# A change to a kernel

A Trainium2 kernel in Tile. Each change is traced through the code before it is run; then its result is given, and at the end why.

## The inputs

From the reference program:

~~~python
D_MODEL = 1024
BATCH = 1
SEQ = 256
DEPTH = 2
N_HEADS = 8
N_KV_HEADS = 2
HEAD_DIM = 64
ATTN_WIDTH = N_HEADS * HEAD_DIM
KV_WIDTH = N_KV_HEADS * HEAD_DIM
WINDOW = 128
ROT_DIM = HEAD_DIM // 4
ROPE_THETA = 500000.0
HGRN_HEADS = 4
HGRN_HEAD_DIM = 128
HGRN_WIDTH = HGRN_HEADS * HGRN_HEAD_DIM
CHUNK = 64
NORM_EPS = 1e-6
MASK_VALUE = -1e30
SPLITS = (ATTN_WIDTH, KV_WIDTH, KV_WIDTH, ATTN_WIDTH,
          HGRN_WIDTH, HGRN_WIDTH, HGRN_WIDTH, HGRN_WIDTH,
          D_MODEL, D_MODEL)
IN_WIDTH = 2 * ATTN_WIDTH + 2 * KV_WIDTH + 4 * HGRN_WIDTH + 2 * D_MODEL
DEPTH_2 = 1
N_ATT_HEADS = 8
ATT_WIDTH = N_ATT_HEADS * HEAD_DIM
Q_BLOCK = 128
CONV_WIDTH = 512
CONV_K = 3
N_GROUPS = 4
EXPERTS_PER_GROUP = 4
N_EXPERTS = N_GROUPS * EXPERTS_PER_GROUP
TOP_K_IN_GROUP = 2
D_EXPERT = 256
PLE_DIM = 256
EPS = 1e-6
NEG_INF = -1e30
PROJ_SIZES = (ATT_WIDTH, ATT_WIDTH, ATT_WIDTH, N_ATT_HEADS,
              CONV_WIDTH, CONV_WIDTH, CONV_WIDTH, D_MODEL, D_MODEL)
def setup_inputs(seed=0):
    out = dict(first_inputs(seed))
    for name, value in second_inputs(seed + 1).items():
        if name != "x":
            out[name + "_2"] = value
    return out
def setup_inputs(seed=0):
    import zlib
    import numpy as np
    out = dict(_drawn_inputs(seed))
    spreads = {}
    factors = {'attn_sinks': 8.0,
     'lb_logits': 6.515,
     'q_norm_g_2': 3.968,
     'k_norm_g_2': 4.785,
     'b_rg_2': 3.176,
     'b_re_2': 21.435,
     'ple_norm_g_2': 6.364}
    for name, (base, spread) in spreads.items():
        noise = np.random.default_rng([zlib.crc32(name.encode()), seed]).standard_normal(out[name].shape)
        drawn = base * np.exp(spread * noise) if base else spread * noise
        out[name] = __import__('jax').numpy.asarray(drawn.astype(out[name].dtype))
    for name, factor in factors.items():
        out[name] = (out[name] * factor).astype(out[name].dtype)
    return out
~~~

## The kernel

This version passes the check below. Parts that the changes do not touch are left out, as marked.

~~~python
from contextlib import ExitStack, contextmanager
from collections import deque
import numpy as np
import concourse.bass as bass
import concourse.tile as tile
from concourse import mybir
F32 = mybir.dt.float32
F32R = mybir.dt.float32r
I32 = mybir.dt.int32
AF = mybir.ActivationFunctionType
OP = mybir.AluOpType
AX = mybir.AxisListType
PSUM = bass.MemoryType.PSUM
SEQ = 256
DM = 1024
KT = DM // 128
EPS = 1e-6
NEG = -1e30
LEVELS = (1, 2, 4, 8, 16, 32)
# ... lines 20 to 25 stand in the diff
    a, b = i[:, None], i[None, :]
    cols, at = [], {}
    def put(name, arr):
        arr = np.asarray(arr, np.float32).reshape(128, -1)
        at[name] = (sum(c.shape[1] for c in cols), arr.shape[1])
        cols.append(arr)
    put("ident", a == b)
    put("ustrict", a < b)
    put("uincl", a <= b)
    put("zeros", np.zeros((128, 128)))
# ... lines 36 to 43 stand in the diff
    n_keep = sum(c.shape[1] for c in cols)
    put("masks", np.stack([(a // (2 * w) == b // (2 * w)) & (a % (2 * w) < w) & (b % (2 * w) >= w)
                           for w in LEVELS], 1))
    return np.concatenate(cols, 1), at, n_keep
class Weights:
    def __init__(self):
        self.parts, self.units, self.off = [], [], 0
    def add(self, tag, arr):
        arr = np.ascontiguousarray(arr).reshape(128, -1)
        self.units.append((tag, self.off, arr.shape[1]))
        self.parts.append(arr.reshape(-1))
        self.off += arr.size
    def rows(self, tag, m):
        k, n = m.shape
        per = min(2048 // n, k // 128)
        m = m.reshape(k // (128 * per), per, 128, n).transpose(0, 2, 1, 3)
        for u in m:
            self.add(tag, u)
# ... lines 62 to 67 left out
def lay_out(w_in, w_up_attn, w_up_hgrn, w_out, w_in_2, w_out_att_2, w_out_conv_2, w_o_2,
            w_gate_2, w_up_2, w_down_2, w_pg_2, w_ple_2):
    ws = Weights()
    for l in range(2):
# ... lines 72 to 80 left out
        ws.cols("uph", w_up_hgrn[l])
        ws.cols("ga", w[:, 3328:4352])
        ws.cols("upa", w_up_attn[l].reshape(2, 4, 64, DM).transpose(1, 0, 2, 3).reshape(512, DM))
        for c in range(2):
            ws.rows("out", w_out[l][:, c * 512:(c + 1) * 512])
    w = w_in_2[0]
    ws.rows("q", w[:, 0:512])
    ws.rows("k", w[:, 512:1024])
    for c in range(2):
        ws.add("v", w[:, 1024 + 260 * c:1284 + 260 * c].reshape(KT, 128, 260).transpose(1, 0, 2))
    ws.cols("cc", w[:, 2056:2568])
    ws.cols("cu", w[:, 2568:3080])
    ws.cols("cb", w[:, 1544:2056])
    ws.cols("gb", w[:, 4104:5128])
    ws.cols("uph", w_out_conv_2[0])
    ws.cols("ga", w[:, 3080:4104])
    ws.cols("upa", w_out_att_2[0])
# ... lines 98 to 108 stand in the diff
class Ctx:
    pass
@contextmanager
def ahead(g, n):
    tc = g.tc
    tc.cur_priority -= n
    g.off += n
    yield
    g.off -= n
    tc.cur_priority += n
def build(tc, h, units, at, n_keep, out):
    nc = tc.nc
    es = ExitStack()
    with es:
        g = Ctx()
        g.nc, g.tc, g.h, g.at = nc, tc, h, at
        g.off = 0
        g.wp = es.enter_context(tc.tile_pool(name="weights", bufs=1))
        g.keep = es.enter_context(tc.tile_pool(name="keep", bufs=1))
        g.acc = es.enter_context(tc.tile_pool(name="acc", bufs=4, space=PSUM))
        g.sm = es.enter_context(tc.tile_pool(name="sm", bufs=4, space=PSUM))
        g.units = units
# ... lines 131 to 133 left out
        with tc.tile_pool(name="first", bufs=1) as pool:
            g.p = pool
            last = second_mix(g, *first_block(g))
        with tc.tile_pool(name="moe", bufs=1, reuse_waits="tile") as pool:
            g.p = pool
            ple_out(g, out, moe(g, last))
def bcast(ap, n=128):
    return bass.AP(tensor=ap.tensor, offset=ap.offset, ap=[[0, n]] + [list(x) for x in ap.ap])
class Stream:
    RAW = 3
    def __init__(self, g):
        self.g = g
        self.loaded = self.split = self.taken = 0
        self.raw, self.half = {}, {}
        self.n = 2 * len(g.units)
        self.done = set()
        self.low = 0
# ... lines 151 to 163 stand in the diff
            else:
                for c in range(2):
                    s = slice(c * w // 2, (c + 1) * w // 2)
                    g.nc.sync.dma_start(out=t[:, s], in_=src[:, s])
            self.raw[self.loaded] = t
            self.loaded += 1
    def prepare(self, upto):
        g = self.g
        while self.split < min(upto, self.limit, self.low + self.bufs):
            i = self.split
            u, s = divmod(i, 2)
            self.load(u + self.RAW)
            w = g.units[u][2] // 2
            raw = self.raw[u][:, s * w:(s + 1) * w]
            hi = t4(g, "whi", F32R, (128, 1040))
            lo = t4(g, "wlo", F32R, (128, 1040))
            with ahead(g, -10), ExitStack() as es:
                for ins in self.behind:
                    es.enter_context(g.tc.issue_after(ins))
                a = g.nc.scalar.copy(hi[:, :w], raw)
                b = g.nc.vector.tensor_sub(lo[:, :w], raw, hi[:, :w].bitcast(F32))
            self.last = a, b
            self.half[i] = (hi, lo, w)
            if s:
                del self.raw[u]
            self.split += 1
    def pump(self):
        if self.split < self.low + self.bufs - self.slack:
            self.prepare(self.split + 1)
    def take(self, tag, n):
        i = self.taken
        assert self.g.units[i // 2][0] == tag, (tag, self.g.units[i // 2])
        self.taken += 1
        self.prepare(i + 1)
        hi, lo, w = self.half[i]
        v = lambda t: t[:, :w].rearrange("p (k c) -> p k c", c=n)
        return i, v(hi), v(lo)
    def free(self, i):
        self.done.add(i)
        del self.half[i]
        while self.low in self.done:
            self.low += 1
# ... lines 206 to 214 left out
    def __init__(self, hi, lo, have=()):
        self.hi, self.lo, self.have = hi, lo, set(have)
class Filler:
# ... lines 218 to 237 left out
    def until(self, gen):
        while gen in self.q:
            before = len(self.q)
# ... lines 241 to 244 left out
def mm3(g, out, wl, wr, first, last):
    nc = g.nc
    (ah, al), (bh, bl) = wl, wr
    nc.tensor.matmul(out, ah, bh, start=first, stop=False)
    nc.tensor.matmul(out, ah, bl, start=False, stop=False)
    nc.tensor.matmul(out, al, bh, start=False, stop=last)
def rows_job(g, specs, act, n, nk=KT, per=None, tile_first=False):
    hT, lT = act.hi, act.lo
    per = per or max(1, min(1024 // n, nk // 2))
    nh = nk // per
    def part(t, ps, j, hi, lo):
        s = slice(t * 128, (t + 1) * 128)
        for k in range(per):
            kk = j * per + k
            mm3(g, ps[:, :n], (hT[:, kk, s], lT[:, kk, s]), (hi[:, k], lo[:, k]), kk == 0, kk == nk - 1)
    if tile_first:
        held = {}
        for t in range(2):
            for tag, evac in specs:
                ps = g.acc.tile([128, 512], F32, tag="acc", name="acc")
# ... lines 265 to 277 left out
    else:
        for tag, evac in specs:
            while len(act.have) < 2:
                yield WAIT
            ps = [g.acc.tile([128, 512], F32, tag="acc", name="acc") for _ in range(2)]
            for jj in range(0, nh, 2):
                held = {}
# ... lines 285 to 296 left out
def cols_job(g, tag, act, ncol, evac, nk=KT):
# ... lines 298 to 301 left out
    hT, lT = act.hi, act.lo
    for c in range(ncol // 128):
        if c % 2 == 0:
            ps = g.acc.tile([128, 2, 256], F32, tag="acc", name="acc")
# ... lines 306 to 320 left out
def start(g, n_keep):
    nc, h = g.nc, g.h
    g.st = Stream(g)
# ... lines 324 to 329 left out
    def c(name, n=0):
        o, k = g.at[name]
        return g.const[:, o:o + (n or k)]
    g.c = c
    g.half = g.keep.tile([128, 8], F32, name="half")
# ... lines 335 to 339 left out
    ps = g.sm.tile([128, 512], F32, tag="s", name="warm")
    for i in range(n):
        g.nc.tensor.matmul(ps[:, 0:256], g.zero[:, 0:128], g.zero, start=True, stop=True)
def rsqrt_mean(g, out, ss, n, scale=1.0, eps=EPS):
# ... lines 344 to 346 left out
class MeanRoot:
    def __init__(self, g, x, scr, scale=1.0):
        self.g, self.x, self.scr, self.scale = g, x, scr, scale
        self.ss = g.p.tile([128, 2], F32, tag="ss", name="ss", bufs=2)
# ... lines 351 to 354 left out
        g, ss = self.g, self.ss
        r = g.p.tile([128, 1], F32, tag="rs", name="rs", bufs=2)
# ... lines 357 to 359 left out
def norm_scale(g, x, wb, h, r, behind=None):
# ... lines 361 to 369 left out
    ss = g.p.tile([128, 2], F32, tag="ss2", name="ss2")
# ... lines 371 to 378 left out
    for _ in range(2):
# ... lines 380 to 387 left out
def split_to(g, hi, lo, src):
    return g.nc.scalar.copy(hi, src), g.nc.vector.tensor_sub(lo, src, hi.bitcast(F32))
# ... lines 390 to 393 left out
        ps = g.sm.tile([128, 4, 128], F32, tag="s", name="tr")
        for k in range(4):
            nc.tensor.transpose(ps[:, k], src[:, (b + k) * 128:(b + k + 1) * 128], g.c("ident"))
        last = split_to(g, dst.hi[:, b:b + 4, s], dst.lo[:, b:b + 4, s], ps)
# ... lines 398 to 419 left out
        last = rest(0, False)
# ... lines 421 to 429 left out
        last = rest(t, True)
    return last
def load_row(g, tag, src, n=DM):
    t = g.p.tile([128, n], F32, tag=tag, name=tag, bufs=g.nwb if tag == "wb" else 1)
# ... lines 434 to 447 left out
    pos = k.tile([128, 2], I32, name="pos")
    nc.sync.dma_start(out=pos, in_=h["positions"][0].rearrange("(t p) -> p t", p=128))
    freq = k.tile([128, 8], F32, name="freq")
    half = np.arange(8, dtype=np.float32)
# ... lines 452 to 475 left out
    return g.p.tile(list(shape), dt, tag="t2", name=name, bufs=g.nt2)
def t4(g, name, dt=F32, shape=(128, 4, 256)):
    return g.mid.tile(list(shape), dt, tag="t4", name=name, bufs=g.nt4)
# ... lines 479 to 483 left out
def t8(g, name, dt=F32, shape=(128, 8, 256)):
    return g.mid.tile(list(shape), dt, tag="t8", name=name, bufs=4)
def silu2(g, out, x, scr):
    g.nc.scalar.activation(scr, x, AF.Tanh, scale=0.5)
# ... lines 488 to 491 left out
    wb = load_row(g, "wb", h["norm_w"][0])
    nc.sync.dma_start(out=g.x[1], in_=h["x"][0, 128:256, :])
    last = None
    for l in range(2):
        last = first_layer(g, l, wb, last)
        wb = load_row(g, "wb", h["norm_w"][1] if l == 0 else h["final_norm_w"])
# ... lines 498 to 514 left out
    both = Pair(g, "lb")
    ps = g.sm.tile([128, 4, 128], F32, tag="s", name="lbp")
    for a in range(4):
        nc.tensor.matmul(ps[:, a], g.c("ident")[0:4, a:a + 1].to_broadcast([4, 128]), g.lbr, start=True, stop=True)
    ps = ps.rearrange("p a d -> p (a d)")
# ... lines 520 to 524 left out
    hT = Act(t8(g, "hTh", F32R), t8(g, "hTl", F32R))
# ... lines 526 to 586 left out
    g.st.bufs, g.st.slack = 6, 1
    bT.hi, bT.lo = t4(g, "bTh", F32R), t4(g, "bTl", F32R)
# ... lines 589 to 592 left out
    aT = attention(g, l, qk, va, zT, jz)
    g.st.bufs, g.st.slack = 8, 0
# ... lines 595 to 602 left out
        g.nc.vector.scalar_tensor_tensor(s, s, 1.0, ps, op0=OP.add, op1=OP.mult)
# ... lines 604 to 609 left out
        nc.vector.scalar_tensor_tensor(s, s, 1.0, ps, op0=OP.add, op1=OP.mult)
        nc.vector.tensor_add(m, m, s)
        hi, lo = (x[:, 2 * c:2 * c + 2] for x in (g.mT.hi, g.mT.lo))
        nc.scalar.activation(hi, m, AF.Copy, scale=0.5)
        nc.vector.scalar_tensor_tensor(lo, m, 0.5, hi.bitcast(F32), op0=OP.mult, op1=OP.subtract)
# ... lines 615 to 618 left out
    hT, lT = g.mT.hi, g.mT.lo
    for c, ts in order:
        ps = {t: g.acc.tile([128, 512], F32, tag="acc", name="acc") for t in ts}
# ... lines 622 to 638 left out
    held = {}
    g.st.bufs, g.st.slack = 9, 0
    g.fl.all()
    if mixed:
        first, last = [(0, (0, 1)), (1, (0,))], [(1, (1,))]
    else:
        first, last = [(0, (0,)), (1, (0,))], [(0, (1,)), (1, (1,))]
# ... lines 646 to 653 left out
    for src, dst, name in ((f, F, "fTp"), (kin, K, "kTp")):
# ... lines 655 to 657 left out
                nc.tensor.transpose(ps[:, a], src[t][:, a * 128:(a + 1) * 128], g.c("ident"))
# ... lines 659 to 662 left out
        ts = slice(t * 128, (t + 1) * 128)
        ps = g.sm.tile([128, 4, 128], F32, tag="s", name="sc")
        for a in range(4):
            nc.tensor.matmul(ps[:, a], K[:, a, ts], qh[:, a, ts], start=True, stop=True)
        nc.vector.tensor_mul(A[:, 4 * t:4 * t + 4], ps, g.c("ident").unsqueeze(1).to_broadcast([128, 4, 128]))
# ... lines 668 to 670 left out
    t_all, at = t2(g, "T"), 0
    T2 = t2(g, "T2", shape=(128, 4, 128))
    for i, w in enumerate(LEVELS):
        ps = g.sm.tile([128, 8, 64], F32, tag="s", name="sc")
# ... lines 675 to 697 left out
    ps = g.sm.tile([128, 8, 64], F32, tag="s", name="sc")
# ... lines 699 to 705 left out
    ps = g.sm.tile([128, 4, 128], F32, tag="s", name="kdp")
    for a in range(4):
        nc.tensor.transpose(ps[:, a], K[:, a, 0:128], g.c("ident"))
# ... lines 709 to 712 left out
    ps = g.sm.tile([128, 4, 128], F32, tag="s", name="U")
# ... lines 714 to 719 left out
        ps = g.sm.tile([128, 4, 128], F32, tag="s", name="o")
# ... lines 721 to 754 left out
        flat = qk[t].rearrange("p h d -> p (h d)")
        ps = g.sm.tile([128, 4, 128], F32, tag="s", name="qTp")
        for j in range(4):
            nc.tensor.transpose(ps[:, j], flat[:, j * 128:(j + 1) * 128], g.c("ident"))
        nc.tensor.transpose(psk[:, t * 128:(t + 1) * 128], flat[:, 512:640], g.c("ident"))
        nc.scalar.copy(qT[:, :, t * 128:(t + 1) * 128], ps)
        nc.scalar.copy(kT[:, t * 128:(t + 1) * 128], psk[:, t * 128:(t + 1) * 128])
    aT = Act(t4(g, "aTh", F32R), t4(g, "aTl", F32R), (0, 1))
# ... lines 763 to 765 left out
        ts = slice(t * 128, (t + 1) * 128)
# ... lines 767 to 773 left out
        ps = g.sm.tile([128, 4, 128], F32, tag="s", name="aTp")
# ... lines 775 to 791 left out
        ps = [g.sm.tile([128, nh, n], F32, tag="s", name="S") for _ in range(2)]
# ... lines 793 to 795 left out
        for half in range(2):
# ... lines 797 to 809 left out
    for half in range(2):
        hs = slice(4 * half, 4 * half + 4)
# ... lines 812 to 821 left out
                nc.tensor.transpose(ps[:, j], P[:, 4 * half + j, b * 128:(b + 1) * 128], g.c("ident"))
# ... lines 823 to 825 left out
def second_mix(g, last, wf):
    nc, h, p, fl = g.nc, g.h, g.p, g.fl
    wb = load_row(g, "wb", h["attn_norm_g_2"][0])
# ... lines 829 to 833 left out
    cw = p.tile([128, 12], F32, name="cw")
    nc.sync.dma_start(out=cw, in_=h["conv_w"])
    nc.vector.tensor_mul(gq[:, 0:1], gq[:, 0:1], gq[:, 1:2])
    hT = Act(t8(g, "hTh", F32R), t8(g, "hTl", F32R))
# ... lines 838 to 900 left out
    for t in range(2):
        if t:
            fl.until(last)
        hh = double_norm(g, g.x[t], wf, wb)
# ... lines 905 to 908 left out
    g.st.bufs, g.st.slack = 6, 1
# ... lines 910 to 912 left out
        for half in range(2):
# ... lines 914 to 917 left out
    for t in range(2):
        ts = slice(t * 128, (t + 1) * 128)
        for src, dst in ((qn[t], qT), (kn[t], kT)):
            ps = g.sm.tile([128, 4, 128], F32, tag="s", name="qT2p")
            for j in range(4):
                nc.tensor.transpose(ps[:, j], src[:, j * 128:(j + 1) * 128], g.c("ident"))
# ... lines 924 to 929 left out
    B = t8(g, "B", shape=(128, 2, 8, 128))
    X = [t4(g, "X", shape=(128, 8, 128)), B[:, 1]]
    band = g.c("neg_band")[:, 128:256].unsqueeze(1).to_broadcast([128, 4, 128])
    for t in range(2):
        for half in range(2):
            hs = slice(4 * half, 4 * half + 4)
            ps = g.sm.tile([128, 4, 128], F32, tag="s", name="cum")
            nc.tensor.matmul(ps, g.c("ones"), L[t][:, half], start=True, stop=True)
# ... lines 938 to 940 left out
    for t in range(2):
        nk = t + 1
        ts = slice(t * 128, (t + 1) * 128)
        def dots(ps, j, hg):
            hs = slice(hg * 64, hg * 64 + 64)
# ... lines 946 to 954 left out
        ps = g.sm.tile([128, 4, 128], F32, tag="s", name="yTp")
# ... lines 956 to 962 left out
    g.st.bufs, g.st.slack = 8, 0
# ... lines 964 to 966 left out
def moe(g, last):
    nc, h, p, fl, tc = g.nc, g.h, g.p, g.fl, g.tc
    g.nwb = 1
    wb = load_row(g, "wb", h["ffn_norm_g_2"][0])
# ... lines 971 to 975 left out
    pt = p.tile([128, 2, 256], F32, tag="sig", name="pt", bufs=3)
    nc.sync.dma_start(out=pt, in_=h["p_2"][0, 0].rearrange("(t p) d -> p t d", p=128))
    pT = [p.tile([128, 2, 256], F32R, tag="sig", name=n, bufs=3) for n in ("pTh", "pTl")]
    ps = g.sm.tile([128, 2, 256], F32, tag="s", name="pTp")
    for t in range(2):
        for k in range(2):
            nc.tensor.transpose(ps[:, k, t * 128:(t + 1) * 128], pt[:, t, k * 128:(k + 1) * 128], g.c("ident"))
    split_to(g, pT[0], pT[1], ps)
    ple = g.ple = []
    def ple_job():
        held = [g.st.take("ple", 1024) for _ in range(2)]
        for t in range(2):
            ple.append(t4(g, f"ple{t}", shape=(128, DM)))
            s = slice(t * 128, (t + 1) * 128)
            for c in range(2):
                cs = slice(c * 512, (c + 1) * 512)
                ps = g.acc.tile([128, 512], F32, tag="acc", name="acc")
                for k, (_, hi, lo) in enumerate(held):
                    mm3(g, ps, (pT[0][:, k, s], pT[1][:, k, s]), (hi[:, 0, cs], lo[:, 0, cs]), k == 0, k == 1)
                nc.scalar.activation(ple[t][:, cs], ps, AF.Copy, scale=0.5)
                yield
        for i, _, _ in held:
            g.st.free(i)
# ... lines 999 to 1019 stand in the diff
        nc.vector.tensor_mul(xw[t][:, c], g.x[t][:, c], wb[:, c])
        ps = g.sm.tile([128, 4, 128], F32, tag="s", name="tr")
        for k in range(4):
            nc.tensor.transpose(ps[:, k], xw[t][:, (4 * b + k) * 128:(4 * b + k + 1) * 128], g.c("ident"))
        ins = nc.scalar.copy(h2T[:, 4 * b:4 * b + 4, ts], ps)
        for k in range(4 * b, 4 * b + 4):
            nc.tensor.matmul(psr[:, t], h2T[:, k, ts], wr[:, k], start=False, stop=(k == KT - 1), skip_group_check=True)
# ... lines 1027 to 1076 stand in the diff
        if b == 0:
            mr.append(MeanRoot(g, g.x[t], hh[t]))
        mr[t].half(b)
        return route(t, b)
    def end(t, moved):
        rs.append(mr[t].end())
        placed = choose(t)
        parts(t, moved, placed)
        combine(t)
    with ahead(g, -20):
        begin(0, 0)
        begin(1, 0)
        moved = begin(0, 1)
        fl.fill(2)
# ... lines 1091 to 1297 stand in the diff
    rs, held = [], {}
    for t in range(2):
        ts = slice(t * 128, (t + 1) * 128)
        xw = t4(g, "xw3", shape=(128, DM))
        with ahead(g, 100):
            for b in range(2):
                c = slice(b * 512, (b + 1) * 512)
                finish(t, b)
                nc.vector.tensor_mul(xw[:, c], g.x[t][:, c], g.wb[:, c])
                ps = g.sm.tile([128, 4, 128], F32, tag="s", name="tr")
                for k in range(4):
                    nc.tensor.transpose(ps[:, k], xw[:, (4 * b + k) * 128:(4 * b + k + 1) * 128], g.c("ident"))
                split_to(g, hT[0][:, 4 * b:4 * b + 4, ts], hT[1][:, 4 * b:4 * b + 4, ts], ps)
            mr = MeanRoot(g, g.x[t], xw, 4.0)
            for c in range(2):
                mr.half(c)
            rs.append(mr.end())
        for c in range(2):
            n = 256 if t and c else 512
            ps = [g.acc.tile([128, 512], F32, tag="acc", name="acc") for _ in range(512 // n)]
# ... lines 1318 to 1320 left out
            for q in range(512 // n):
                for j in range(4):
                    _, hi, lo = held[c, j]
                    for k in range(2):
                        kk = 2 * j + k
# ... lines 1326 to 1329 left out
                c2 = slice(c * 512 + q * n, c * 512 + (q + 1) * n)
# ... lines 1331 to 1334 left out
_WEIGHTS = ["w_in", "w_up_attn", "w_up_hgrn", "w_out", "w_in_2", "w_out_att_2", "w_out_conv_2", "w_o_2",
# ... lines 1336 to 1338 left out
def host_arrays(inputs):
    inputs = {k: np.asarray(v) for k, v in inputs.items()}
    ws = lay_out(**{n: inputs[n] for n in _WEIGHTS})
# ... lines 1342 to 1350 left out
def kernel(**inputs):
    import concourse.bacc as bacc
    from concourse.bass_utils import run_bass_kernel_spmd
    arrays, units, at, n_keep = host_arrays(inputs)
# ... lines 1355 to 1362 left out
~~~

## The check

Each version is built for the chip and then run in the instruction-level simulator with its race detector on. The run must end, and the outputs must be finite and agree with the reference within bounds. A version can fail by a data race, a semaphore race, a deadlock, NaN or inf, wrong values, a read of memory that it has not written, or a refusal by the build. The simulator fills memory that was never written with NaN and refuses most reads of bytes that still belong to an earlier tile. Tile gives a tile its slot at its first write; tiles of one tag take their slots in the order in which the code first writes them, while other ready work may be reordered; a deadlock over slots is found when the kernel is built. The race detector takes semaphore waits and drains, with what follows from them, as order. Queue order serves between TensorE's matmuls and transposes, except in the row-tile case below; on another engine it does not order a compute instruction's write after an earlier compute instruction's read, whatever the distance. It also counts as data races, when nothing orders them, two engines on one PSUM bank and 32-partition quadrant, reads included; two matmuls from different row tiles of one tiling mode into one bank and quadrant; and two Pool instructions in which different Q7 cores both read or both write the same 16 partitions, the cores being counted from each operand's start partition. A wait on an engine's compute instruction covers its earlier compute instructions. Most reads of SBUF or PSUM bytes last written under another tensor's name are refused, padding included.

## Change 1, to the kernel above

~~~diff
--- before.py
+++ after.py
@@ -20,6 +20,8 @@
 NL = len(LEVELS)
 NG, EG = 4, 4
 NE = NG * EG
+NP = NE // 2
+CAP = 64
 ENGINES = (mybir.EngineType.PE, mybir.EngineType.DVE, mybir.EngineType.Activation, mybir.EngineType.Pool, mybir.EngineType.SP)
 def constants():
     i = np.arange(128)
@@ -36,8 +38,7 @@
     put("neg_band", np.concatenate([np.where(b > a, 0.0, NEG), np.where(b <= a, 0.0, NEG)], 1))
     put("ones", np.ones((128, 128)))
     put("lstrict", a > b)
-    put("iota", np.broadcast_to(np.concatenate([b + 1024 * i for i in range(4)], 1), (128, 512)))
-    put("offs", np.broadcast_to(1024.0 * np.arange(4), (128, 4)))
+    put("iota", np.broadcast_to(b[:, :CAP] + 1, (128, CAP)))
     j, k = np.arange(4)[None, :], np.arange(4)[:, None]
     put("before", np.broadcast_to((j < k).reshape(1, 16), (128, 16)))
     put("prio", np.broadcast_to(4.0 - np.arange(4), (128, 4)))
@@ -98,11 +99,15 @@
     for c in range(2):
         ws.rows("out", w_o_2[0][:, c * 512:(c + 1) * 512])
     ws.rows("ple", w_ple_2[0])
-    for e in range(NE + 1):
-        if e < NE:
-            ws.rows("gu", np.concatenate([w_gate_2[0, e], w_up_2[0, e]], 1))
-        if e:
-            ws.rows("down", w_down_2[0, e - 1])
+    for q in range(NP + 1):
+        if q < NP:
+            gu = [np.concatenate([w_gate_2[0, e], w_up_2[0, e]], 1) for e in (2 * q, 2 * q + 1)]
+            for j in range(2):
+                for m in gu:
+                    ws.rows("gu", m[j * 512:(j + 1) * 512])
+        if q:
+            for e in (2 * q - 2, 2 * q - 1):
+                ws.rows("down", w_down_2[0, e])
     for c in range(2):
         ws.rows("pg", w_pg_2[0][:, c * 512:(c + 1) * 512])
     return ws
@@ -151,13 +156,50 @@
         self.bufs, self.slack = 9, 0
         self.behind = ()
         self.limit = self.n
+        tags = [u[0] for u in g.units]
+        self.plain0, self.plain1 = tags.index("gu"), tags.index("pg")
+        self.used, self.limit = self.plain0, 2 * self.plain0
+        self.pieces = {}
+    def fetch(self, ahead):
+        g = self.g
+        while self.loaded < min(self.used + ahead, self.plain1):
+            i = self.loaded
+            tag, off, w = g.units[i]
+            src = g.h["w_all"][off:off + 128 * w].rearrange("(p c) -> p c", p=128)
+            h = w // 2
+            if (i - self.plain0) % 4 == 0:
+                t = g.wp.tile([128, 2080], F32, tag="raw", name="raw", bufs=3)
+                g.nc.sync.dma_start(out=t[:, :w], in_=src)
+                self.pieces[i] = t[:, :h], t[:, h:w]
+            else:
+                self.pieces[i] = [t4(g, "wx", F32, (128, 1040))[:, :h] for _ in range(2)]
+                for c, t in enumerate(self.pieces[i]):
+                    g.nc.sync.dma_start(out=t, in_=src[:, c * h:(c + 1) * h])
+            self.loaded += 1
+    def plain(self, tag, n):
+        i = self.used
+        assert self.g.units[i][0] == tag
+        self.fetch(1)
+        self.used += 1
+        return [x.rearrange("p (k c) -> p k c", c=n) for x in self.pieces.pop(i)]
+    def refill(self):
+        self.fetch(12)
+        k = self.used + 12 - self.plain1
+        if self.loaded >= self.plain1 and k > 0:
+            if self.split < 2 * self.plain1:
+                self.split = self.low = self.taken = 2 * self.plain1
+                self.limit, self.bufs = self.n, 8
+            first = (self.plain1 - 12 - self.plain0) % 4
+            raws = len([j for j in range(k) if (j + first) % 4 == 0])
+            self.RAW = min(3, raws)
+            self.prepare(min(2 * self.plain1 + k - raws, 2 * self.plain1 + 2 * raws))
     def after(self, *ins):
         self.behind = [i.ins for i in ins]
     def load(self, upto):
         g = self.g
-        while self.loaded < min(upto, len(g.units)):
+        while self.loaded < min(upto, len(g.units) if self.used > self.plain0 else self.plain0):
             tag, off, w = g.units[self.loaded]
-            t = g.wp.tile([128, 2080], F32, tag="raw", name="raw", bufs=self.RAW)
+            t = g.wp.tile([128, 2080], F32, tag="raw", name="raw", bufs=3)
             src = g.h["w_all"][off:off + 128 * w].rearrange("(p c) -> p c", p=128)
             if self.loaded:
                 g.nc.sync.dma_start(out=t[:, :w], in_=src)
@@ -999,21 +1041,20 @@
     def small(name, shape, dt=F32):
         return p.tile([128] + list(shape), dt, name=name)
     g.st.bufs, g.st.slack = 10, 0
-    gu0 = 2 * [u[0] for u in g.units].index("gu")
-    g.st.limit = gu0 + 5
     prio = g.c("prio")
     hh, hl, xw, rs, D = [], [], [], [], []
     h2T = t8(g, "h2T")
     psr = g.sm.tile([128, 2, 20], F32, tag="s", name="psr")
-    psp = g.sm.tile([128, 3, 4], F32, tag="s", name="psp")
-    lg, oh, gd, pos = (small(n, s) for n, s in (("lg", (2, 20)), ("oh", (2, 4)), ("gd", (2, 4)), ("pos", (2, 4))))
-    slot = small("slot", (2,))
-    gm, key, gsum, comb = small("gm", (2,)), small("gk", (2, 4)), small("gsum", (2,)), small("comb", (2, 4, 4))
+    psp = g.sm.tile([128, 3, NE], F32, tag="s", name="psp")
+    lg, oh, gd = (small(n, s) for n, s in (("lg", (2, 20)), ("oh", (2, 4)), ("gd", (2, 4))))
+    gm, kg, gsum, comb = small("gm", (2,)), small("kg", (2, 4)), small("gsum", (2,)), small("comb", (2, 4, 4))
+    rank, sel, place = small("rank", (2, 4, 4)), small("sel", (2, 4, 4)), small("place", (2, NE))
     for t in range(2):
         xw.append(t4(g, f"xw{t}", shape=(128, DM)))
         hh.append(t4(g, f"hh{t}", F32R, (128, DM)))
         hl.append(t4(g, f"hl{t}", F32R, (128, DM)))
-        D.append(small(f"D{t}", (4, 128), F32R))
+        D.append(small(f"D{t}", (NE, CAP), F32R))
+    flat = lambda a: a.rearrange("p g e -> p (g e)")
     def route(t, b):
         c = slice(b * 512, (b + 1) * 512)
         ts = slice(t * 128, (t + 1) * 128)
@@ -1027,50 +1068,53 @@
         return ins
     def choose(t):
         nc.vector.scalar_tensor_tensor(lg[:, t], psr[:, t], rs[t], br, op0=OP.mult, op1=OP.add)
-        lt, m, kt = lg[:, t, 0:4], gm[:, t:t + 1], key[:, t]
+        lt, m, kt = lg[:, t, 0:4], gm[:, t:t + 1], kg[:, t]
+        le = lg[:, t, 4:20].rearrange("p (g e) -> p g e", e=4)
+        lj = le.unsqueeze(2).to_broadcast([128, 4, 4, 4])
+        li = le.unsqueeze(3).to_broadcast([128, 4, 4, 4])
+        beat, tie = small(f"beat{t}", (4, 4, 4)), small(f"tie{t}", (4, 4, 4))
         nc.vector.tensor_reduce(m, lt, op=OP.max, axis=AX.X)
+        nc.vector.tensor_tensor(tie, lj, li, op=OP.is_equal)
         nc.vector.tensor_scalar(gd[:, t], lt, m, None, op0=OP.subtract)
+        nc.vector.tensor_tensor(beat, lj, li, op=OP.is_gt)
         nc.vector.scalar_tensor_tensor(kt, gd[:, t], 0.0, prio, op0=OP.is_equal, op1=OP.mult)
+        nc.vector.tensor_mul(tie.rearrange("p g i j -> p g (i j)"), tie.rearrange("p g i j -> p g (i j)"),
+                             g.c("before").unsqueeze(1).to_broadcast([128, 4, 16]))
         nc.vector.tensor_reduce(m, kt, op=OP.max, axis=AX.X)
+        nc.vector.tensor_add(beat, beat, tie)
         nc.vector.tensor_scalar(oh[:, t], kt, m, None, op0=OP.is_equal)
+        nc.vector.tensor_reduce(rank[:, t], beat, op=OP.add, axis=AX.X)
+        nc.vector.scalar_tensor_tensor(sel[:, t], rank[:, t], 2.0, oh[:, t].unsqueeze(2).to_broadcast([128, 4, 4]),
+                                       op0=OP.is_lt, op1=OP.mult)
         if t == 0:
-            nc.tensor.matmul(psp[:, 0], g.c("ustrict"), oh[:, 0], start=True, stop=True)
-            nc.tensor.matmul(psp[:, 1], g.c("ones"), oh[:, 0], start=True, stop=False)
+            nc.tensor.matmul(psp[:, 0], g.c("ustrict"), flat(sel[:, 0]), start=True, stop=True)
+            nc.tensor.matmul(psp[:, 1], g.c("ones"), flat(sel[:, 0]), start=True, stop=False)
         else:
-            nc.tensor.matmul(psp[:, 1], g.c("ustrict"), oh[:, 1], start=False, stop=True)
-        nc.vector.tensor_add(pos[:, t], psp[:, t], g.c("offs"))
-        nc.vector.scalar_tensor_tensor(key[:, t], pos[:, t], 1.0, oh[:, t], op0=OP.mult, op1=OP.mult,
-                                       accum_out=slot[:, t:t + 1])
-        return nc.vector.tensor_scalar(D[t].rearrange("p g s -> p (g s)"), g.c("iota"), slot[:, t:t + 1], None,
-                                       op0=OP.is_equal)
+            nc.tensor.matmul(psp[:, 1], g.c("ustrict"), flat(sel[:, 1]), start=False, stop=True)
+        nc.vector.scalar_tensor_tensor(place[:, t], psp[:, t], 1.0, flat(sel[:, t]), op0=OP.add, op1=OP.mult)
+        for i in range(2):
+            e = slice(8 * i, 8 * i + 8)
+            last = nc.vector.tensor_tensor(D[t][:, e], place[:, t, e].unsqueeze(2).to_broadcast([128, 8, CAP]),
+                                           g.c("iota").unsqueeze(1).to_broadcast([128, 8, CAP]), op=OP.is_equal)
+        return last
     def parts(t, a, b):
         with tc.issue_after(a.ins), tc.issue_after(b.ins):
             nc.scalar.activation(hh[t], xw[t], AF.Copy, scale=rs[t])
             nc.vector.scalar_tensor_tensor(hl[t], xw[t], rs[t], hh[t].bitcast(F32), op0=OP.mult, op1=OP.subtract)
     def combine(t):
         le = lg[:, t, 4:20].rearrange("p (g e) -> p g e", e=4)
-        lj = le.unsqueeze(2).to_broadcast([128, 4, 4, 4])
-        li = le.unsqueeze(3).to_broadcast([128, 4, 4, 4])
-        m4, d, beat, tie = small(f"m4{t}", (4,)), small(f"d{t}", (4, 4)), small(f"beat{t}", (4, 4, 4)), small(f"tie{t}", (4, 4, 4))
-        rank, s4 = small(f"rank{t}", (4, 4)), small(f"s4{t}", (4,))
-        ge = small(f"ge{t}", (4,))
+        m4, d, s4, ge = small(f"m4{t}", (4,)), small(f"d{t}", (4, 4)), small(f"s4{t}", (4,)), small(f"ge{t}", (4,))
         ex = lambda a: a.unsqueeze(2).to_broadcast([128, 4, 4])
         nc.scalar.activation(ge, gd[:, t], AF.Exp, accum_out=gsum[:, t:t + 1])
         nc.vector.tensor_reduce(m4, le, op=OP.max, axis=AX.X)
         nc.vector.tensor_sub(d, le, ex(m4))
         nc.scalar.activation(d, d, AF.Exp)
-        nc.vector.tensor_tensor(tie, lj, li, op=OP.is_equal)
-        nc.vector.tensor_tensor(beat, lj, li, op=OP.is_gt)
-        nc.vector.tensor_mul(tie.rearrange("p g i j -> p g (i j)"), tie.rearrange("p g i j -> p g (i j)"),
-                             g.c("before").unsqueeze(1).to_broadcast([128, 4, 16]))
-        nc.vector.tensor_add(beat, beat, tie)
-        nc.vector.tensor_reduce(rank, beat, op=OP.add, axis=AX.X)
-        nc.vector.scalar_tensor_tensor(d, rank, 2.0, d, op0=OP.is_lt, op1=OP.mult)
+        nc.vector.scalar_tensor_tensor(d, rank[:, t], 2.0, d, op0=OP.is_lt, op1=OP.mult)
         nc.vector.tensor_reduce(s4, d, op=OP.add, axis=AX.X)
         nc.vector.tensor_scalar(s4, s4, gsum[:, t:t + 1], None, op0=OP.mult)
         nc.vector.reciprocal(s4, s4)
         nc.vector.tensor_mul(s4, s4, oh[:, t])
-        return nc.vector.tensor_mul(comb[:, t], d, ex(s4))
+        nc.vector.tensor_mul(comb[:, t], d, ex(s4))
     mr = []
     nc.tensor.matmul(psr.rearrange("p t c -> p (t c)"), g.c("ident"), g.c("zeros", 40), start=True, stop=True)
     def begin(t, b):
@@ -1091,207 +1135,181 @@
         end(0, moved)
         fl.until(last)
         fl.add(ple_job())
+        g.st.prepare(g.st.limit)
+        g.st.fetch(8)
         end(1, begin(1, 1))
     fl.all()
+    g.st.fetch(11)
     cnt = small("cnt", (1,))
     cnti = small("cnti", (1,), I32)
-    hs = [[t8(g, f"hs{i}", F32R, (128, 4, 512)) for _ in range(2)] for i in "hl"]
+    hs = [[t8(g, f"hs{i}", F32, (128, 4, 512)) for _ in range(2)] for i in range(2)]
+    slots = [d.rearrange("p e s -> p (e s)") for d in D]
     held = {}
-    def gather(k, t, i):
+    def gather(i, k, t, j):
         ks = slice(k * 128, (k + 1) * 128)
-        if t == 0 and i == 0:
+        if t == 0 and j == 0:
             held[k] = g.acc.tile([128, 512], F32, tag="acc", name="acc")
-        nc.tensor.matmul(held[k], (hh, hl)[i][t][:, ks], D[t].rearrange("p g s -> p (g s)"),
-                         start=(t == 0 and i == 0), stop=(t == 1 and i == 1))
-        if t and i:
-            return split_to(g, hs[0][k // 4][:, k % 4], hs[1][k // 4][:, k % 4], held[k])
-    for t, i in ((0, 0), (0, 1), (1, 0), (1, 1)):
+        nc.tensor.matmul(held[k], (hh, hl)[j][t][:, ks], slots[t][:, i * 512:(i + 1) * 512],
+                         start=(t == 0 and j == 0), stop=(t == 1 and j == 1))
+        if t and j:
+            copy = nc.vector.tensor_copy if k % 2 else nc.scalar.copy
+            copy(hs[i][k // 4][:, k % 4], held[k])
+    for t, j in ((0, 0), (0, 1), (1, 0), (1, 1)):
         for k in range(4):
-            gather(k, t, i)
+            gather(0, k, t, j)
     for k in range(4, KT):
-        for t, i in ((0, 0), (0, 1), (1, 0), (1, 1)):
-            last = gather(k, t, i)
-    g.st.limit = g.st.n
-    cs = small("cs", (4, 4))
-    DT = small("DT", (4, 256), F32R)
+        for t, j in ((0, 0), (0, 1), (1, 0), (1, 1)):
+            gather(0, k, t, j)
+    g.st.fetch(12)
+    cs = small("cs", (NP,))
+    DT = small("DT", (NP, 256), F32R)
     def to_slots():
         for t in range(2):
-            nc.tensor.matmul(psp[:, 2], g.c("ones"), oh[:, t], start=(t == 0), stop=(t == 1))
+            nc.tensor.matmul(psp[:, 2], g.c("ones"), flat(sel[:, t]), start=(t == 0), stop=(t == 1))
         nc.vector.tensor_reduce(cnt, psp[:, 2], op=OP.max, axis=AX.X)
         nc.vector.tensor_copy(cnti, cnt)
-        psc = g.sm.tile([128, 4, 4], F32, tag="s", name="psc")
-        for gi in range(NG):
+        psc = g.sm.tile([128, NP, 2], F32, tag="s", name="psc")
+        for q in range(NP):
             for t in range(2):
-                nc.tensor.matmul(psc[:, gi], D[t][:, gi].bitcast(F32), comb[:, t, gi], start=(t == 0), stop=(t == 1))
-        nc.vector.tensor_copy(cs, psc)
+                nc.tensor.matmul(psc[:, q], slots[t][:, q * 128:(q + 1) * 128].bitcast(F32),
+                                 flat(comb[:, t])[:, 2 * q:2 * q + 2], start=(t == 0), stop=(t == 1))
+        for i in range(2):
+            r = slice(64 * i, 64 * i + 64)
+            nc.vector.tensor_copy(cs[r], psc[r, :, i])
         for t in range(2):
-            ps = g.sm.tile([128, 4, 128], F32, tag="s", name="DTp")
-            for gi in range(NG):
-                nc.tensor.transpose(ps[:, gi], D[t][:, gi].bitcast(F32), g.c("ident"))
-            nc.scalar.copy(DT[:, :, t * 128:(t + 1) * 128], ps)
+            for b in range(2):
+                ps = g.sm.tile([128, 4, 128], F32, tag="s", name="DTp")
+                for q in range(4):
+                    o = (4 * b + q) * 128
+                    nc.tensor.transpose(ps[:, q], slots[t][:, o:o + 128].bitcast(F32), g.c("ident"))
+                nc.scalar.copy(DT[:, 4 * b:4 * b + 4, t * 128:(t + 1) * 128], ps)
     acc, hid, y = [], {}, {}
-    def gate_up(e, parts):
-        gi = e // EG
-        if 0 in parts:
-            hid[e] = g.sm.tile([128, 512], F32, tag="s", name="au") if e != 1 else g.acc.tile([128, 512], F32, tag="acc", name="au")
-        for j in parts:
-            if j == 9:
-                continue
-            i, hi, lo = g.st.take("gu", 512)
-            for k in range(2):
-                kk = 2 * j + k
-                ss = slice(gi * 128, (gi + 1) * 128)
-                mm3(g, hid[e], tuple(a[kk // 4][:, kk % 4, ss] for a in hs), (hi[:, k], lo[:, k]), kk == 0, kk == KT - 1)
-            g.st.free(i)
-            g.st.pump()
-            g.st.pump()
-        if 9 in parts:
-            ps = hid[e]
-            a = p.tile([128, 256], F32, tag="hid", name="hid", bufs=2)
-            nc.scalar.activation(a, ps[:, 0:256], AF.Silu)
-            nc.vector.scalar_tensor_tensor(a, a, cs[:, gi, e % EG:e % EG + 1], ps[:, 256:512],
-                                           op0=OP.mult, op1=OP.mult)
-            hid[e] = a
-    def turn(e):
+    def gate_up(q, j):
+        if j == 0:
+            hid[q] = g.sm.tile([128, 512], F32, tag="s", name="au")
+        w = [g.st.plain("gu", 512) for _ in range(2)]
+        for k in range(4):
+            kk = 4 * j + k
+            for i in range(2):
+                half, o = divmod(2 * q + i, 8)
+                nc.tensor.matmul(hid[q][64 * i:64 * i + 64], hs[half][kk // 4][:, kk % 4, o * 64:(o + 1) * 64],
+                                 w[i][k // 2][:, k % 2], start=(kk == 0), stop=(kk == KT - 1), skip_group_check=True)
+        g.st.refill()
+    def product(q):
+        ps = hid[q]
+        a = p.tile([128, 256], F32, tag="hid", name="hid", bufs=2)
+        nc.scalar.activation(a, ps[:, 0:256], AF.Silu)
+        nc.vector.scalar_tensor_tensor(a, a, cs[:, q:q + 1], ps[:, 256:512], op0=OP.mult, op1=OP.mult)
+        hid[q] = a
+    def turn(q):
         ps = g.sm.tile([128, 2, 128], F32, tag="s", name="hTp")
         for k in range(2):
-            nc.tensor.transpose(ps[:, k], hid[e][:, k * 128:(k + 1) * 128], g.c("ident"))
-        hT = (p.tile([128, 2, 128], F32R, tag="hidh", name="hidh", bufs=2),
-              p.tile([128, 2, 128], F32R, tag="hidl", name="hidl", bufs=2))
-        split_to(g, hT[0], hT[1], ps)
-        hid[e] = hT
-    def down(e):
-        gi = e // EG
-        if e % EG == 0:
-            y[gi] = [g.sm.tile([128, 512], F32, tag="s", name="y") for _ in range(2)]
-        hT = hid.pop(e)
-        w = []
-        order = [(c, k) for c in range(2) for k in range(2)] if e == NE - 1 else [(c, k) for k in range(2) for c in range(2)]
-        for n, (c, k) in enumerate(order):
-            while len(w) <= k:
-                w.append(g.st.take("down", 1024))
-            i, hi, lo = w[k]
+            nc.tensor.transpose(ps[:, k], hid[q][:, k * 128:(k + 1) * 128], g.c("ident"))
+        hid[q] = p.tile([128, 2, 128], F32, tag="hidT", name="hidT", bufs=2)
+        nc.scalar.copy(hid[q], ps)
+    def down(q):
+        hT = hid.pop(q)
+        w = [g.st.plain("down", 1024) for _ in range(2)]
+        y[q] = t4(g, "yh", F32R, (128, DM)), t4(g, "yl", F32R, (128, DM))
+        for c in range(2):
             c2 = slice(c * 512, (c + 1) * 512)
-            mm3(g, y[gi][c], (hT[0][:, k], hT[1][:, k]), (hi[:, 0, c2], lo[:, 0, c2]),
-                e % EG == 0 and k == 0, e % EG == EG - 1 and k == 1)
-            if (c, k) in (order[1], order[3]) and e < NE - 1:
-                g.st.free(i)
-                g.st.pump()
-                g.st.pump()
-        if e % EG == EG - 1:
-            out = (t4(g, "yh", F32R, (128, DM)), t4(g, "yl", F32R, (128, DM)))
-            for c in range(2):
-                c2 = slice(c * 512, (c + 1) * 512)
-                last = split_to(g, out[0][:, c2], out[1][:, c2], y[gi][c])
-            y[gi] = out
-        if e == NE - 1:
-            g.st.limit = g.st.n
-            g.st.after(*last)
-            for i, _, _ in w:
-                g.st.free(i)
-    def scatter(gi, t):
+            ps = g.sm.tile([128, 512], F32, tag="s", name="y")
+            for k in range(2):
+                for i in range(2):
+                    nc.tensor.matmul(ps[64 * i:64 * i + 64], hT[:, k, 64 * i:64 * i + 64], w[i][k][:, 0, c2],
+                                     start=(k == 0), stop=(k == 1), skip_group_check=True)
+            split_to(g, y[q][0][:, c2], y[q][1][:, c2], ps)
+        g.st.refill()
+    def scatter(q, t):
         if not acc:
             acc.extend([g.acc.tile([128, 512], F32, tag="acc", name="acc") for _ in range(2)] for _ in range(2))
         ts = slice(t * 128, (t + 1) * 128)
         for c in range(2):
             c2 = slice(c * 512, (c + 1) * 512)
-            for k in range(2):
-                nc.tensor.matmul(acc[t][c], DT[:, gi, ts], y[gi][k][:, c2],
-                                 start=(gi == 0 and k == 0), stop=(gi == NG - 1 and k == 1))
+            for i in range(2):
+                nc.tensor.matmul(acc[t][c], DT[:, q, ts], y[q][i][:, c2],
+                                 start=(q == 0 and i == 0), stop=(q == NP - 1 and i == 1))
     def finish(t, c):
         if c == 0:
-            scatter(NG - 1, t)
+            scatter(NP - 1, t)
         c2 = slice(c * 512, (c + 1) * 512)
         nc.vector.tensor_add(g.x[t][:, c2], g.x[t][:, c2], acc[t][c])
+    tc.mark_branch_hint_location("past", "LikelyTaken", engines=list(ENGINES))
+    to_slots()
+    gate_up(0, 0)
+    gate_up(0, 1)
+    product(0)
+    for k in range(KT):
+        for t, j in ((0, 0), (0, 1), (1, 0), (1, 1)):
+            gather(1, k, t, j)
+    overflow(g, cnti, wb, rs, place, comb)
     g.wb = load_row(g, "wb", h["ple_norm_g_2"][0])
-    g.st.bufs = 6
-    tc.mark_branch_hint_location("past", "LikelyTaken", engines=list(ENGINES))
-    gate_up(0, (0, 1))
-    to_slots()
-    gate_up(0, (2, 3, 9))
-    gate_up(1, (0, 1))
-    g.st.after()
-    overflow(g, cnti, hh, hl, pos, oh, comb)
-    g.st.bufs, g.st.slack = 10, 0
-    g.st.limit = g.st.n - 8 + 3
-    for e in range(NE):
-        if e + 1 < NE and e:
-            gate_up(e + 1, (0, 1))
-        turn(e)
-        if e + 1 < NE:
-            gate_up(e + 1, (2, 3, 9))
-        if e % EG == 0 and e:
+    for q in range(NP):
+        if q + 1 < NP:
+            gate_up(q + 1, 0)
+        turn(q)
+        if q + 1 < NP:
+            gate_up(q + 1, 1)
+            product(q + 1)
+        if q:
             for t in range(2):
-                scatter(e // EG - 1, t)
-        down(e)
+                scatter(q - 1, t)
+        down(q)
     return finish
-def overflow(g, cnti, hh, hl, pos, oh, comb):
+def overflow(g, cnti, wb, rs, place, comb):
     nc, h, p, tc = g.nc, g.h, g.p, g.tc
     first = [i for i, u in enumerate(g.units) if u[0] == "gu"]
     second = [i for i, u in enumerate(g.units) if u[0] == "down"]
     n = nc.values_load(cnti[0:1, 0:1], min_val=0, max_val=SEQ)
-    with tc.If(n > 128, label="past"):
-        D, DT = [], p.tile([128, 256], F32R, tag="oDT", name="oDT")
+    with tc.If(n > CAP, label="past"):
+        hT = [t4(g, "ohT") for _ in range(2)]
+        cw = []
         for t in range(2):
-            sel = p.tile([128, 2, 4], F32, tag="osel", name="osel", bufs=2)
-            d = p.tile([128, 128], F32R, tag="oD", name="oD", bufs=2)
-            nc.vector.scalar_tensor_tensor(sel[:, 1], pos[:, t], -128.0, g.c("offs"), op0=OP.add, op1=OP.subtract)
-            nc.vector.tensor_mul(sel[:, 0], sel[:, 1], oh[:, t])
-            nc.vector.scalar_tensor_tensor(sel[:, 1], sel[:, 1], 0.0, oh[:, t], op0=OP.is_ge, op1=OP.mult)
-            r = p.tile([128, 2], F32, tag="or", name="or", bufs=2)
-            nc.vector.tensor_reduce(r, sel, op=OP.add, axis=AX.X)
-            nc.vector.tensor_scalar(d, g.c("iota", 128), r[:, 0:1], r[:, 1:2], op0=OP.is_equal, op1=OP.mult)
-            D.append(d)
-            ps = g.sm.tile([128, 128], F32, tag="s", name="oDTp")
-            nc.tensor.transpose(ps, d.bitcast(F32), g.c("ident"))
-            nc.scalar.copy(DT[:, t * 128:(t + 1) * 128], ps)
-        hs = [t4(g, n, F32R, (128, KT, 128)) for n in ("ohsh", "ohsl")]
-        for k in range(KT):
-            ks = slice(k * 128, (k + 1) * 128)
-            ps = g.sm.tile([128, 128], F32, tag="s", name="oacc")
-            for i, (t, a) in enumerate(((0, hh), (1, hh), (0, hl), (1, hl))):
-                nc.tensor.matmul(ps, a[t][:, ks], D[t], start=(i == 0), stop=(i == 3))
-            split_to(g, hs[0][:, k], hs[1][:, k], ps)
-        cs = p.tile([128, NE], F32, tag="ocs", name="ocs")
-        ps = g.sm.tile([128, NE], F32, tag="s", name="ocsp")
-        for t in range(2):
-            nc.tensor.matmul(ps, D[t].bitcast(F32), comb[:, t].rearrange("p g e -> p (g e)"),
-                             start=(t == 0), stop=(t == 1))
-        nc.vector.tensor_copy(cs, ps)
+            ts = slice(t * 128, (t + 1) * 128)
+            xw = t4(g, "oxw", shape=(128, DM))
+            nc.vector.tensor_mul(xw, g.x[t], wb)
+            for b in range(2):
+                ps = g.sm.tile([128, 4, 128], F32, tag="s", name="otr")
+                for k in range(4):
+                    nc.tensor.transpose(ps[:, k], xw[:, (4 * b + k) * 128:(4 * b + k + 1) * 128], g.c("ident"))
+                nc.scalar.copy(hT[b][:, :, ts], ps)
+            w = p.tile([128, NE], F32, tag="ocw", name="ocw", bufs=2)
+            nc.vector.scalar_tensor_tensor(w, place[:, t], CAP + 0.5, comb[:, t].rearrange("p g e -> p (g e)"),
+                                           op0=OP.is_gt, op1=OP.mult)
+            nc.vector.tensor_scalar(w, w, rs[t], None, op0=OP.mult)
+            cw.append(w)
         def weights(u, s):
             _, off, w = g.units[u]
-            raw = p.tile([128, 512], F32, tag="oraw", name="oraw")
-            hi = p.tile([128, 512], F32R, tag="ohi", name="ohi")
-            lo = p.tile([128, 512], F32R, tag="olo", name="olo")
+            raw = p.tile([128, 512], F32, tag="sig", name="oraw", bufs=3)
             src = h["w_all"][off:off + 128 * w].rearrange("(p c) -> p c", p=128)
             nc.sync.dma_start(out=raw, in_=src[:, s * 512:(s + 1) * 512])
-            split_to(g, hi, lo, raw)
-            return hi, lo
-        out = (t4(g, "oyh", F32R, (128, DM)), t4(g, "oyl", F32R, (128, DM)))
+            return raw
         for e in range(NE):
-            au = g.sm.tile([128, 512], F32, tag="s", name="oau")
+            q, i = divmod(e, 2)
+            au = [g.sm.tile([128, 512], F32, tag="s", name="oau") for _ in range(2)]
             for k in range(KT):
-                mm3(g, au, (hs[0][:, k], hs[1][:, k]), weights(first[2 * e + k // 4], k % 4), k == 0, k == KT - 1)
-            a = p.tile([128, 256], F32, tag="oa", name="oa")
-            nc.scalar.activation(a, au[:, 0:256], AF.Silu)
-            nc.vector.scalar_tensor_tensor(a, a, cs[:, e:e + 1], au[:, 256:512], op0=OP.mult, op1=OP.mult)
-            ps = g.sm.tile([128, 2, 128], F32, tag="s", name="ohTp")
-            for k in range(2):
-                nc.tensor.transpose(ps[:, k], a[:, k * 128:(k + 1) * 128], g.c("ident"))
-            hT = (p.tile([128, 2, 128], F32R, tag="ohTh", name="ohTh"),
-                  p.tile([128, 2, 128], F32R, tag="ohTl", name="ohTl"))
-            split_to(g, hT[0], hT[1], ps)
+                w = weights(first[4 * q + 2 * (k // 4) + i], k % 4)
+                for t in range(2):
+                    nc.tensor.matmul(au[t], hT[k // 4][:, k % 4, t * 128:(t + 1) * 128], w, start=(k == 0), stop=(k == KT - 1))
+            aT = []
+            for t in range(2):
+                a = p.tile([128, 256], F32, tag="hid", name="oa", bufs=2)
+                nc.scalar.activation(a, au[t][:, 0:256], AF.Silu, scale=rs[t])
+                nc.vector.scalar_tensor_tensor(a, a, cw[t][:, e:e + 1], au[t][:, 256:512], op0=OP.mult, op1=OP.mult)
+                ps = g.sm.tile([128, 2, 128], F32, tag="s", name="oaTp")
+                for k in range(2):
+                    nc.tensor.transpose(ps[:, k], a[:, k * 128:(k + 1) * 128], g.c("ident"))
+                aT.append(p.tile([128, 2, 128], F32, tag="hidT", name="oaT", bufs=2))
+                nc.scalar.copy(aT[t], ps)
             for c in range(2):
                 c2 = slice(c * 512, (c + 1) * 512)
-                ps = g.sm.tile([128, 512], F32, tag="s", name="oy")
+                ps = [g.sm.tile([128, 512], F32, tag="s", name="oy") for _ in range(2)]
                 for k in range(2):
-                    mm3(g, ps, (hT[0][:, k], hT[1][:, k]), weights(second[e], 2 * k + c), k == 0, k == 1)
-                split_to(g, out[0][:, c2], out[1][:, c2], ps)
+                    w = weights(second[e], 2 * k + c)
+                    for t in range(2):
+                        nc.tensor.matmul(ps[t], aT[t][:, k], w, start=(k == 0), stop=(k == 1))
                 for t in range(2):
-                    ps = g.sm.tile([128, 512], F32, tag="s", name="ox")
-                    for k in range(2):
-                        nc.tensor.matmul(ps, DT[:, t * 128:(t + 1) * 128], out[k][:, c2], start=(k == 0), stop=(k == 1))
-                    nc.vector.tensor_add(g.x[t][:, c2], g.x[t][:, c2], ps)
+                    nc.vector.tensor_add(g.x[t][:, c2], g.x[t][:, c2], ps[t])
 def ple_out(g, out, finish):
     nc, h, p = g.nc, g.h, g.p
     hT = t8(g, "h3h", F32R), t8(g, "h3l", F32R)
~~~

### Trace

1. Hunks, in order.
- `NP = 8`, `CAP = 64` are added.
- Constants: `iota` shrinks from 512 to 64 columns, holding 1..64, and `offs` goes.
- `lay_out`: weights are ordered by expert pair, four `gu` units per pair, then the previous pair's two `down` units.
- `Stream`: `fetch`, `plain` and `refill` load unsplit F32 units into tag `raw` (3 buffers) or into pairs of `t4` tiles. `load` stops at `plain0` until experts begin.
- `moe` setup: `psp` becomes [128,3,16], `D` becomes [128,16,64], and `rank`, `sel`, `place` are new.
- `choose` and `combine`: the per-expert rank moves forward.
- `gather`, `to_slots`, `gate_up`, `turn`, `down`, `scatter` are rewritten; `gate_up` and `down` use 64-row column tiles per expert, with F32 operands.
- `overflow`: it recomputes all tokens for excess places, allocating under tags `t4`, `ocw`, `sig`, `hid`, `hidT` and `s` and reading `wb` and `rs`.

2. Does unit order match use? Each half of `gu` is 512x512, so `per = min(2048 // 512, 4) = 4`: one unit of 2048 columns. For q=0 the order is j0e0, j0e1, j1e0, j1e1. Use is `gate_up(0,0)` and `gate_up(0,1)`, two `plain("gu")` each. Then q=0 runs `gate_up(1,0)`, `gate_up(1,1)`, `down(0)`, and the layout has gu(1) then down(0). The last trip uses down(7), which is the layout's q=8. There are 48 units, so the asserts hold. `w[i][k // 2][:, k % 2]` reads a 1024-column piece seen as [128,2,512]; `down` reads [128,1,1024]. Shapes agree.

3. Routing values. `beat` compares `lj > li`, ties use j<i, and `rank < 2` times `oh` gives `sel`. `psp[:, 0]` is the strict prefix for t=0. `psp[:, 1]` starts with the column total and adds the t=1 prefix with `start=False`. Could the second start damage `psp[:, 0]`? That column's group is already finished, and the Trainium skill's PSUM page says `first_mm` clears bits and not data. `place = (psp + 1) * sel` is 1-based, so unselected zeros never equal an `iota` value of 1..64. Places above 64 match nothing and go only to overflow.

4. Two 64-row tiles in one bank. `hid[q][64 * i:64 * i + 64]` is written with `start=(kk == 0)` for i=0 and i=1. Each uses K=128 rows, so the row tile is the same; outputs occupy quadrants 0–1 and 2–3. Can i=1's start erase i=0's bits? The zero region is bank times written quadrants, so these groups are independent, and column tiles may share a bank. `down` has the same form. Partitions 0 and 64 are legal column starts.

5. Slot mapping. Expert 2q+i uses `divmod(2 * q + i, 8)`: q=3, i=1 gives half 0, slots 448–511; q=4, i=0 gives half 1, slots 0–63. Partition 64i+s is then slot s of expert 2q+i. `psc[:, q]` has two columns, and `cs[r] = psc[r, :, i]` picks the expert's own on rows 64i, with input and output in the same quadrants. `DT[:, q]` transposes the same 128 columns. `scatter` starts at q=0,i=0 and stops at q=7,i=1. Consistent.

6. Raw slots. A window of 12 holds exactly three units with index %4 = 0. `gate_up` and `down` emit reads of both used units before `refill`, so unit 12 can take unit 0's slot. Before that, `prepare(g.st.limit)` loads up to `plain0`, after `fl.until(last)` has finished the output job; `fetch(8)` then begins at index 0. The ple unit plus indices 0 and 4 fit three slots.

7. `t4` count, a deadlock question. `nt4` is left out. In the earlier code at e=7, `pump` can hold ten halves (20 tiles), beside two `ple` and two `yh/yl`: 24 places were in use. New peaks: at `fetch(8)` with `end(1)`, 12 + 4 ple halves + 2 ple + 4 hh/hl + one `xw` = 23. At `fetch(12)`, 18 + 2 + 4 = 24. In overflow, 18 + 2 + hT 2 + oxw at most 2 = 24, hh/hl being finished by `gather(1, ...)`. In the main loop, 18 + 2 + two y tiles = 22, since `scatter(q - 1, t)` precedes `down(q)`. No peak passes the earlier one.

8. End of the stream. With 48 units, `first = 36 % 4 = 0`. At k=2, raws=1: prepare one half, from one raw and two freed `t4`. At k=4: two halves. At k=6, raws=2: four halves; `load(u + 2)` takes two raws, while the first pg raw is already released by its second split. At k=10, raws=3: six halves. At k=12 nothing more is due; `take` fetches the rest. `low`, `taken` and `split` are reset together, so the tag assertion sees `pg`.

9. PSUM and `t8` slots. `psp` dies at `cnt`. In the loop `au`, `hTp` and two `y` fit four `s` slots. `gather(1)` releases every `acc` tile before `scatter` takes four. Four `hs` tiles need `h2T` gone; its reads end in the last `begin`. The `h3` pair needs hs[0], finished after q=3.

10. Overflow. `hid[0]` stays live across the If in a two-slot tag. Do two `oa` tiles then deadlock? Slots come from a free pool; `oa` for t=1 takes the slot t=0 releases after its transposes. `hidT` is empty then. `sig` held `pt`, `pTh`, `pTl`, finished by `fl.all()`. `wb` has one buffer, but `g.wb = load_row(...)` comes after `overflow`. `rs` has two buffers, both still the MoE values. Numerically, Silu takes `scale=rs[t]` and `cw` carries `comb * rs`, so both factors are normalised once. `first[4 * q + 2 * (k // 4) + i]` follows the new layout.

11. Space. `D` adds 4 KiB and `DT` 4 KiB. Removed `oraw/ohi/olo` (6), `oDT` and `oD` (2), `oa` and `ohT` pairs (3), and hidh/hidl against hidT (2) give back 13 KiB. `iota` shrinks too.

12. Operands: `hs`, weights and `hidT` are F32 with F32; `hh/hl` with `D`, and `DT` with `y`, are F32R with F32R; the bitcast sides pair with F32. No Pool access to PSUM is added.

13. Forecast: no fault was followed to a failure. The riskiest access is the shared bank in `gate_up`, closed by `hid[q][64 * i:64 * i + 64]` lying in separate quadrants. The residual risk is the tight `t4` count, whose constant is not printed. The version should pass.

Verdict before the run: it passes the check (chance of passing: 75 in 100).

### Result

The version deadlocked.

~~~text
DeadlockException: Deadlock detected!
Tile wb_7551 (needed by I-7552, InstDMACopy from kernel.py::476) is waiting for a slot of tag 'wb' (without tag= or offset=, a tile's tag is its name) of pool 'moe' (bufs=1); all of that tag's slots are held by wb_5857.
Tile oa_6401 (needed by I-6330, BassTileConditionalBlock from kernel.py::1264) is waiting for a slot of tag 'hid' of pool 'moe' (bufs=2); only 1 of that tag's slots is held (by hid_6265), but this control-flow block can't start until as many are free as its body uses.
Tile raw_7562 (needed by I-7563, InstDMACopy from kernel.py::172) is waiting for a slot of tag 'raw' (without tag= or offset=, a tile's tag is its name) of pool 'weights' (bufs=3); all of that tag's slots are held by raw_6014, raw_6112, raw_6243.
If the tiles on a line above must be live at the same time, raise bufs= for their tag or give some of them another tag.
  line 1377, in kernel: with tile.TileContext(nc) as tc:
~~~

## Trying a fix

The second line of the message names the root: the conditional block needs tag `hid` of pool `moe` (bufs=2), hid_6265 holds one slot, and the body's `oa` tiles use two. `product(0)` writes `hid[0]` before `overflow`, and `turn(0)` reads it only afterwards. Step 10 relied on one `oa` reusing the slot of the other, but the block reserves what its body uses before it starts. The `wb` wait follows, since `overflow` reads wb_5857 before the new load may replace it; the `raw` wait most likely follows too, because later expert work stands behind the block. The change set this off by allocating `oa` under `hid`. The body needs a slot apart from the live tile. Moving `product(0)` behind the block would instead keep its PSUM slot occupied. At the block, `hidT` and `sig` hold nothing live.

~~~diff
--- before.py
+++ after.py
@@ -1294,5 +1294,5 @@
             aT = []
             for t in range(2):
-                a = p.tile([128, 256], F32, tag="hid", name="oa", bufs=2)
+                a = p.tile([128, 256], F32, tag="oa", name="oa", bufs=1)
                 nc.scalar.activation(a, au[t][:, 0:256], AF.Silu, scale=rs[t])
                 nc.vector.scalar_tensor_tensor(a, a, cw[t][:, e:e + 1], au[t][:, 256:512], op0=OP.mult, op1=OP.mult)
~~~

The body no longer asks for `hid`. One `oa` slot suffices, because each tile's transposes stand in the code before the next tile's first write. It adds 1 KiB per partition, against a net 5 KiB given back by the larger tiles in step 11. The block's reservation may hide a second shortage in `t4`, where 18 weight pieces, two `ple` tiles and four body tiles make 24 and the limit is not printed. Values and races remain unrun, but passing is more likely than not. Chance of passing: 77 in 100.

The patched version passed the check.

The run confirms that the block can start once `oa` leaves `hid`; the `wb` and `raw` waits went with it, and no `t4` shortage appeared. The patch cures the fault for the check; the patched version was not run on a chip. It gives up the second `oa` slot: the t=1 activation waits for the transposes of t=0. The result does not say whether the branch was taken.

## Why change 1 failed

The deciding rule comes from Tile: an `If` is scheduled as one discrete unit, so the slots that its body uses for tiles first written inside it have to be free at entry, and reuse inside the body cannot make up for a tile whose last reader stands behind the block.

Before the change the same order stood in the code, with part 9 of `gate_up(0, (2, 3, 9))` writing `hid[0]` ahead of `overflow`. There `oa` had its own tag, `tag="oa"`, so the live tile took nothing from the block.

On a chip. The build stops while the instructions are being ordered, so no program exists and nothing reaches a chip.

The trace in hindsight. Step 10 asked the right question, "Do two `oa` tiles then deadlock?", and closed it wrongly with "`oa` for t=1 takes the slot t=0 releases after its transposes." Such reuse is possible inside the branch, as the patched `bufs=1` shows, but the build still asked for both `hid` slots to be free at entry.

The printed lines gave the count: `product(0)` precedes `overflow`, `turn(q)` for q=0 follows it, and the body's `oa` tiles, two for each expert, share `bufs=2` with the live `hid[0]`. The step had noted that `hid[0]` is live across the If, yet did not charge it against entry. What it says of `wb` is true: the load comes after `overflow` and only waits behind the block.

Step 13 ranked the `gate_up` bank and the `t4` count as the risks, and the message names neither; the patched version passed with both unchanged.

To carry over. When a tile inside a Tile `If` block shares a tag with one written before the block and read after it, subtract the live tiles from `bufs` and compare the rest with the slots the whole body uses.
